# A change to a kernel

A Trainium2 kernel in raw Bass. Each change is traced through the code before it is run; then its result is given, and at the end why.

## The inputs

From the reference program:

~~~python
D_MODEL = 1024
BATCH = 1
SEQ = 256
DEPTH = 2
D_FF = 2816
EPS = 1e-6
Q_BLOCK = 128
NEG_INF = -1e30
MLA_HEADS = 8
MLA_NOPE_DIM = 64
MLA_ROPE_DIM = 32
MLA_V_DIM = 64
MLA_Q_RANK = 256
MLA_KV_RANK = 128
ROPE_BASE = 10000.0
DIFF_HEADS = 8
DIFF_HEAD_DIM = 32
POOL_WINDOWS = (2, 4, 8, 16)
POOL_GROUP = 128
POOL_WIDTH = POOL_GROUP * len(POOL_WINDOWS)
N_BRANCH = 3
BRANCH_WIDTH = 512
DIFF_QK = DIFF_HEADS * 2 * DIFF_HEAD_DIM
DIFF_V = DIFF_HEADS * 2 * DIFF_HEAD_DIM
GATE_WIDTH = N_BRANCH * D_MODEL
IN_SPLITS = (MLA_Q_RANK, MLA_KV_RANK, MLA_ROPE_DIM, DIFF_QK, DIFF_QK, DIFF_V, POOL_WIDTH, GATE_WIDTH)
IN_WIDTH = sum(IN_SPLITS)
SB_HEADS = 8
SB_HEAD_DIM = D_MODEL // SB_HEADS
SB_WIDTH = SB_HEADS * SB_HEAD_DIM
SB_BLOCK = 128
S5_WIDTH = D_MODEL // 2
S5_GROUP = 16
S5_GROUPS = S5_WIDTH // S5_GROUP
S5_STATE = 64
S5_DT_MIN = 1e-3
S5_DT_MAX = 1e-1
EVEN_IN = 4 * SB_WIDTH + 2 * S5_WIDTH
EVEN_MIX = SB_WIDTH + S5_WIDTH
GLA_HEADS = 4
GLA_KEY = D_MODEL // 2
def setup_inputs(seed=0):
    out = dict(first_inputs(seed))
    for name, value in second_inputs(seed + 1).items():
        if name != "x":
            out[name + "_2"] = value
    return out
def setup_inputs(seed=0):
    import zlib
    import numpy as np
    out = dict(_drawn_inputs(seed))
    spreads = {}
    factors = {'ffn1_norm': 3.031,
     'mla_q_norm': 8.0,
     'mla_kv_norm': 8.0,
     'pool_b': 5.53,
     'sb_q_norm_g_2': 8.0,
     'sb_k_norm_g_2': 8.0,
     's5_lambda_re_2': 64.0,
     's5_lambda_im_2': 32.856,
     's5_log_dt_2': 35.016,
     's5_b_re_2': 45.296,
     's5_b_im_2': 46.92,
     's5_c_re_2': 46.624,
     's5_c_im_2': 46.128,
     's5_b_glu_2': 25.773,
     'gla_o_norm_g_2': 17.35}
    for name, (base, spread) in spreads.items():
        noise = np.random.default_rng([zlib.crc32(name.encode()), seed]).standard_normal(out[name].shape)
        drawn = base * np.exp(spread * noise) if base else spread * noise
        out[name] = __import__('jax').numpy.asarray(drawn.astype(out[name].dtype))
    for name, factor in factors.items():
        out[name] = (out[name] * factor).astype(out[name].dtype)
    return out
~~~

## The kernel

This version passes the check below. Parts that the changes do not touch are left out, as marked.

~~~python
from contextlib import ExitStack
from itertools import accumulate
import numpy as np
import concourse.bass as bass
from concourse import mybir
ALU = mybir.AluOpType
ACT = mybir.ActivationFunctionType
AX = mybir.AxisListType
F32 = mybir.dt.float32
F32R = mybir.dt.float32r
I32 = mybir.dt.int32
P = 128
SEQ = 256
D = 1024
DT = D // P
# ... lines 16 to 19 left out
SLOT = 2048
# ... lines 21 to 25 left out
FC = 2 * P
FF_STEPS = D_FF // FC
HEADS = 8
NOPE, ROPE, VD = 64, 32, 64
QK = NOPE + ROPE
MLA_SCALE = QK ** -0.5
DH = 32
DIFF_SCALE = DH ** -0.5
# ... lines 34 to 36 left out
BR = 512
T_TRI, T_CAUSAL, T_STRICT, T_CHUNK = 0, 128, 512, 640
T_SEG, T_CNT, T_INVF, T_SIGN = 768, 1024, 1088, 1089
T_TIME, T_IDENT, T_WIDTH = 1090, 1346, 1474
V_N1, V_NM, V_N2, V_QN, V_KVN, V_SUB = 0, 8, 16, 24, 26, 27
# ... lines 42 to 44 left out
S_CQ, S_CKV, S_DQ, S_UQ, S_UKV, S_DK, S_DV, S_POOL, S_GATE = 0, 1, 2, 4, 5, 6, 8, 10, 12
S_BRANCH, S_OUT, MIX_SLOTS = 24, 30, 34
# ... lines 47 to 66 stand in the diff
TABLE_STEPS = (7, 8, 9)
TABLE_SLOTS = [3 * s + 2 for s in TABLE_STEPS]
LINE, ROOM = 8, 128
def below(rows):
    return (LINE - rows // 4) % ROOM
THREE, SQUARE, FULL, ENTRY = -64, 64, 0, 32
# ... lines 73 to 79 stand in the diff
ODD_AT = [below(FULL if G_V <= n < G_OUT else THREE) for n in range(ODD_SLOTS)]
FIRST_AT, APART_AT, LAST_AT = ffn_at((3, 6)), ffn_at(()), ffn_at(TABLE_SLOTS + [TABLE_SLOTS[1] + 1])
AT = (FIRST_AT + MIX_AT + APART_AT + (APART_AT + MIX_AT + APART_AT) * (DEPTH - 2) + APART_AT + MIX_AT + LAST_AT
# ... lines 83 to 87 left out
    def __init__(self, sem, base=0):
        self.sem, self.base = sem, base
    def __call__(self, count):
        return self.sem, self.base + count
class Core:
    def __init__(self, nc, ctx, weights):
# ... lines 94 to 100 left out
        self.tab = sb("table", [P, T_WIDTH])
        self.constants = sb("constants", [P, 2])
        self.eps, self.quarter = self.constants[:, 0:1], self.constants[:, 1:2]
        self.wh = sb("w_high", [P, RING, SLOT + ROOM], F32R)
        self.wl = sb("w_low", [P, RING, SLOT + ROOM], F32R)
        self.rstd = sb("rstd", [P, SEQ + 2])
        self.h = sb("resid", [P, DT, SEQ])
        self.x = sb("x", [P, 2, DT, SEQ], F32R)
        self.xh, self.xl = self.x[:, 0], self.x[:, 1]
        with ExitStack() as inner:
            self.parts = inner.enter_context(nc.sbuf_tensor("sum_parts", [P, 2, SEQ], F32R))
# ... lines 112 to 115 left out
        self.ones = sb("ones", [P, 5, P])
# ... lines 117 to 119 left out
        self.ps = ctx.enter_context(nc.psum_tensor("ps", [P, 8, 512], F32))
        self.landed = [self.sem(f"landed{j}") for j in range(RING)]
        self.hi_made, self.lo_made, self.done = self.sem("hi_made"), self.sem("lo_made"), self.sem("bank_filled")
        self.resid_done, self.sq_made, self.sum_made, self.mean_made, self.root_made, self.rstd_made = (
            self.sem(s) for s in ("resid_done", "sq_made", "sum_made", "mean_made", "root_made", "rstd_made"))
# ... lines 125 to 128 left out
        self.narrow = {}
# ... lines 130 to 133 left out
    def bank(self, b, width=512):
        return self.ps[:, b, 0:width]
    def halves(self, b):
        return self.ps[:, b, :].rearrange("p (a t) -> p a t", a=2)
# ... lines 138 to 159 left out
    def scale(self, n):
        return self.rstd[:, 0:SEQ].unsqueeze(1).to_broadcast([P, n, SEQ])
    def scale_column(self, t):
        return self.rstd[:, SEQ + t:SEQ + t + 1]
    def made(self, n):
        return PAIR_PARTS if n < 2 else PAIR_PARTS + THIRD_PARTS + n - 2
# ... lines 166 to 179 left out
    def split_low(self, dve, n):
# ... lines 181 to 187 left out
        gained, gain, f = self.narrow[n]
# ... lines 189 to 194 left out
        return self.narrow[n][2] if n in self.narrow and self.narrow[n][2] else SIZES[n]
# ... lines 196 to 198 left out
    def weights_at(self, n, kt, width):
        return (self.slot(w, n)[:, 0:kt * width].rearrange("p (k n) -> p k n", k=kt) for w in (self.wh, self.wl))
def exact3(pe, out, ah, al, bh, bl, start, stop):
    pe.matmul(out, ah, bh, start=start, stop=False, skip_group_check=True)
    pe.matmul(out, ah, bl, start=False, stop=False, skip_group_check=True)
    return pe.matmul(out, al, bh, start=False, stop=stop, skip_group_check=True)
# ... lines 205 to 207 left out
def four_columns(pe, out, w, x):
    for half in range(2):
        for q in range(4):
            k = 4 * half + q
            mm = pe.matmul(out[QUAD * q:QUAD * q + QUAD, :], w[:, k, :], x[:, k, :], start=(half == 0), stop=(half == 1),
                           skip_group_check=True)
    return mm
# ... lines 215 to 217 left out
        for n, bank in enumerate(banks):
# ... lines 219 to 226 left out
def project(c, pe, bank, n, kt, norm=None, tokens=False, width=FC, copies=None, midway={}):
    wh, wl = c.weights_at(n, kt, width)
# ... lines 229 to 237 left out
        xh, xl = (c.xh, c.xl) if copies is None or k >= COPIED else (copies[:, 0], copies[:, 1])
# ... lines 239 to 249 left out
def values_half(c, pe, banks, n, half, between=None):
    wh, wl = c.weights_at(n, DT // 2, 2 * FC)
    pe.wait_ge(c.lo_made, c.made(n))
    for i, bank in enumerate(banks):
# ... lines 254 to 264 left out
B_SUM, COPIED = 3, 1
class Norm:
    def __init__(self, c, i, gain, fed, tokens=None, bank=B_SUM):
        self.c, self.gain, self.fed, self.spare, self.bank = c, gain, fed, c.rt, bank
        self.turned = None if tokens is None else Tally(c.column_made, tokens)
        self.x_high, self.x_low = (Tally(s, 4 * (i - 1) + PIECES) for s in (c.xh_made, c.xl_made))
        self.squared = Tally(c.sq_made, 4 * i)
        self.summed, self.averaged = Tally(c.sum_made, i), Tally(c.mean_made, i)
# ... lines 273 to 311 left out
    def mean(self, pe):
        self.average(pe).then_inc(self.c.mean_made, 1)
# ... lines 314 to 322 left out
    def columns(self, dve):
        c = self.c
        for t in range(2):
            f = slice(t * P, (t + 1) * P)
            ins = dve.tensor_tensor_reduce(self.spare[:, f], c.rstd[:, f], c.tab[:, T_IDENT:T_IDENT + P], 1.0, 0.0, ALU.mult,
                                           ALU.add, c.rstd[:, SEQ + t:SEQ + t + 1])
        ins.then_inc(c.column_made, 1)
# ... lines 330 to 346 left out
    def mean(self, pe):
        pe.wait_ge(self.share_made, 1)
        super().mean(pe)
# ... lines 350 to 363 left out
    def mean(self, pe):
        c, e = self.c, self.e
        pe.wait_ge(e.sum_made, 1)
        pe.matmul(c.bank(B_SUM + 1, SEQ), c.ones[:, 0, :], e.sq[:, 2, :], start=True, stop=True).then_inc(c.mean_made, 1)
# ... lines 368 to 378 left out
    def columns(self, dve):
        c, e = self.c, self.e
        for t in range(2):
            f = slice(t * P, (t + 1) * P)
            ins = dve.tensor_tensor_reduce(e.mix[:, f], e.mix[:, f], c.tab[:, T_IDENT:T_IDENT + P], 1.0, 0.0, ALU.mult,
                                           ALU.add, e.turn[:, t:t + 1])
        c.dve_link(ins)
        dve.scalar_tensor_tensor(out=e.turn[:, 2:4], in0=e.turn[:, 0:2], scalar=EPS, in1=e.turn[:, 0:2], op0=ALU.mult,
                                 op1=ALU.mult)
        dve.reciprocal(c.rstd[:, SEQ:SEQ + 2], e.turn[:, 0:2]).then_inc(c.column_made, 1)
# ... lines 389 to 406 left out
        self.c, self.b, self.base, self.units = c, b, base, units
        self.norm, self.next, self.before, self.aside = norm, following, before, aside
# ... lines 409 to 411 left out
        self.filled = Tally(c.done, units)
    def scalar(self, act):
        c, b, base = self.c, self.b, self.base
# ... lines 415 to 448 left out
        c, b, base = self.c, self.b, self.base
        scale = c.scale(2)
# ... lines 451 to 499 left out
        c, b, base = self.c, self.b, self.base
# ... lines 501 to 546 left out
        c, b, base = self.c, self.b, self.base
# ... lines 548 to 572 left out
        c, b, base = self.c, self.b, self.base
        scale = c.scale(2)
# ... lines 575 to 614 left out
        c, b, base = self.c, self.b, self.base
# ... lines 616 to 678 left out
    for part in PI_PARTS:
        ln(dve.scalar_tensor_tensor(out=ang, in0=turns, scalar=-part, in1=ang, op0=ALU.mult, op1=ALU.add))
    ln(dve.tensor_scalar(ang, ang, PI_LOW, -PI_LOW, ALU.min, ALU.max))
class Setup(Nothing):
    def __init__(self, c, ctx, x, first, table, pos, vectors):
        self.c, self.x, self.first, self.table, self.pos, self.vectors, self.norm = c, x, first, table, pos, vectors, None
# ... lines 685 to 689 left out
        self.rows, self.weights = self.room[:, :, 0, :], self.room[:, :, 1:3, :]
# ... lines 691 to 700 left out
    def pair_high(self, act, b, which=slice(0, 2)):
        c = self.c
        act.activation(self.pair(c.wh, b, which), self.weights[:, b, which, :], ACT.Copy).then_inc(c.hi_made, 1)
    def pair_low(self, dve, b, which=slice(0, 2)):
# ... lines 705 to 725 left out
    def sync(self, sp):
# ... lines 727 to 731 left out
        for b, s in enumerate((self.half_in, c.landed[2])):
            half = slice(b * SLOT // 2, (b + 1) * SLOT // 2)
# ... lines 734 to 820 left out
            act.activation(c.sin[:, :], self.ang[:, :], ACT.Sin).then_inc(self.sines_made, 1)
            act.activation(c.cos[:, :], self.turns[:, :], ACT.Sin).then_inc(self.sines_made, 1)
# ... lines 823 to 830 stand in the diff
         + [(n, 0, "resid") for n in range(S_OUT, MIX_SLOTS)])
def unit_of(n, part=0):
    return next(u for u, x in enumerate(UNITS) if x[:2] == (n, part))
FIRST_KV, FIRST_PAIRED, FIRST_BRANCH = unit_of(S_UKV), unit_of(S_DK), unit_of(S_BRANCH)
def unit_bank(u):
    if FIRST_KV <= u < FIRST_KV + 3:
        return B_S + 1 + u - FIRST_KV
    if u == FIRST_KV + 3:
# ... lines 839 to 855 stand in the diff
    merged_low=4, x_copied=1)
class MixerBuffers:
    def __init__(self, c, ctx):
        sb = lambda n, shape, dt=F32: ctx.enter_context(c.nc.sbuf_tensor(f"mix_{n}", shape, dt))
        self.arena = sb("arena", [P, 10, SEQ])
        self.kr = sb("k_rope", [P, SEQ])
        self.q, self.k, self.v = sb("q", [P, HEADS, SEQ]), sb("k", [P, HEADS, SEQ]), sb("v", [P, 2, HEADS * VD])
        self.dq, self.dk, self.dv = sb("dq", [P, 4, SEQ]), sb("dk", [P, 4, SEQ]), sb("dv", [P, 2, BR])
        self.pp = sb("pool_in", [P, 4, PAD + SEQ])
        self.sc, self.pr = sb("scores", [P, 2, 3 * P]), sb("probs", [P, 2, 3 * P])
        self.bias = sb("bias", [P, 2, 3 * P])
        self.pt = sb("probs_t", [P, 2, 3 * P])
        self.mx, self.nm, self.rs, self.rr = (sb(n, [P, 4]) for n in ("max", "neg_max", "row_sum", "inv_sum"))
# ... lines 869 to 876 left out
class Mixer:
    def __init__(self, c, m, l, base, units, norm, following):
# ... lines 879 to 886 stand in the diff
        return self.m.bias[:, 0, 0:QUAD]
    def half_spread(self):
        return self.m.bias[:, 1, 0:P]
    def diff_root(self):
        return self.m.arena[:, 0, :]
    def gate(self, b, i):
# ... lines 893 to 898 stand in the diff
        c, m, t = self.c, self.m, self.t
        flat = m.arena[:, :, :].rearrange("p a t -> p (a t)")
        pa, pb = (flat[:, i * 4 * (PAD + SEQ):(i + 1) * 4 * (PAD + SEQ)].rearrange("p (g t) -> p g t", g=4)
                  for i in range(2))
        pool.wait_ge(*self.norm.x_low(4))
# ... lines 904 to 910 stand in the diff
            pool.tensor_scalar(m.bias[:, h % 2, :], c.dist[:, :], -SLOPES[h] / DIFF_SCALE, None,
                               ALU.mult).then_inc(t["bias_made"].sem, 1)
        make_bias(0)
        make_bias(1)
        pool.wait_ge(*t["q_roped"](1))
# ... lines 916 to 918 left out
        pool.wait_ge(*t["read_d"](emptied(unit_of(S_POOL + 1))))
# ... lines 920 to 925 left out
        for h in range(2, HEADS):
            make_bias(h)
# ... lines 928 to 934 stand in the diff
            c.split_high(act, base + n + RING)
        def evac(u):
            n, part, _ = UNITS[u]
            bank = unit_bank(u)
            act.wait_ge(*self.filled(u))
# ... lines 940 to 949 left out
            ins.then_inc(t["read_a"].sem, 1)
        def tanh(n):
            act.wait_ge(*t["read_d"](emptied(unit_of(n))))
            act.activation(self.gate_of(n), self.gate_of(n), ACT.Tanh, scale=0.5).then_inc(t["gated"].sem, 1)
        def exps(a):
            maps, scale = (1, MLA_SCALE) if a < HEADS else (2, DIFF_SCALE)
            act.wait_ge(*t["max_made"](a + 1))
            if a:
                act.wait_ge(*t["turned"](a))
            for mm in range(maps):
                for j, cols in enumerate((slice(0, P), slice(P, 3 * P))):
                    i = 2 * mm + j
                    ins = act.activation(m.pr[:, mm, cols], m.sc[:, mm, cols], ACT.Exp, bias=m.nm[:, i:i + 1], scale=scale,
                                         accum_out=m.rs[:, i:i + 1])
            ins.then_inc(t["exped"].sem, 1)
        def copy_turned(a):
            act.wait_ge(*t["turned"](a + 1))
            if a >= 2:
                act.wait_ge(*t["pv_done"](a - 1))
            act.activation(m.pt[:, a % 2, :], c.bank(B_T, 3 * P), ACT.Copy).then_inc(t["turned_copied"].sem, 1)
        def diff_square(p):
            act.wait_ge(*t["o_read"](HEADS // 2 + p + 1))
            act.activation(m.dq[:, p, :], od[:, p, :], ACT.Square).then_inc(t["d_sq"].sem, 1)
        def out_high(p):
            act.wait_ge(*t["pv_done"](2 * p + 2))
# ... lines 975 to 993 stand in the diff
        for p in range(4):
            evac(unit_of(S_UKV, p))
        after(S_UQ)
# ... lines 997 to 999 left out
        act.wait_ge(*self.norm.turned(1))
# ... lines 1001 to 1020 left out
        def merged_high(i):
            act.wait_ge(*t["merged"](i + 5))
            o = m.yh[:, 2 * i:2 * i + 2, :] if i < 2 else m.ph[:, 2 * i - 4:2 * i - 2, :]
            act.activation(o, self.merged(i), ACT.Copy).then_inc(t["merged_high"].sem, 1)
        for n in range(S_BRANCH, S_OUT):
            if n == S_BRANCH:
                act.preload_act_table(ACT.Sqrt)
                act.wait_ge(*t["d_step"](2))
                act.activation(self.diff_root(), c.bank(B_SUMS, SEQ), ACT.Sqrt, bias=c.eps[:, 0:1], scale=1.0 / (2 * DH)).then_inc(t["d_step"].sem, 1)
# ... lines 1030 to 1033 left out
            if n == S_BRANCH + 1:
                act.wait_ge(*t["d_step"](6))
                act.activation(m.yh[:, 4:8, :], m.dk[:, :, :], ACT.Copy).then_inc(t["d_step"].sem, 1)
# ... lines 1037 to 1041 left out
            self.next.square(act, b)
        after(MIX_SLOTS - 1)
# ... lines 1044 to 1050 stand in the diff
                  for i in range(2))
        cqh, cql, kvh, kvl = m.yh[:, 4:6], m.yl[:, 4:6], m.yh[:, 6:7], m.yl[:, 6:7]
        od = m.v[:, :, :].rearrange("p t (a n) -> p (t a) n", n=SEQ)
        def after(n):
            c.split_low(dve, base + n + RING)
        def evac(n):
# ... lines 1057 to 1069 stand in the diff
            elif n >= S_GATE:
                o = self.gate_of(n)
            else:
                i = 2 * (n - S_POOL)
                o = m.pp[:, i:i + 2, PAD:]
            dve.tensor_tensor(o, ps, c.scale(2), ALU.mult).then_inc(t["read_d"].sem, 1)
        def turned(r, rc, x, cos, sin):
            swap = [(i + ROPE // 2) % ROPE for i in range(ROPE)]
            ln(dve.stream_shuffle(r, x, swap))
            ln(dve.tensor_tensor(rc, x, cos, ALU.mult))
            ln(dve.tensor_tensor(r, r, sin, ALU.mult))
# ... lines 1081 to 1098 left out
        def normalise(a):
            diff = a >= HEADS
            pr, rr = m.pr, m.rr
# ... lines 1102 to 1118 left out
        def take_out(a):
# ... lines 1120 to 1122 left out
            if a < HEADS:
                dve.wait_ge(*t["o_high"](p + 1))
                dve.tensor_tensor(m.yl[:, p, :], c.bank(B_O, SEQ), m.yh[:, p, :].bitcast(F32),
                                  ALU.subtract).then_inc(t["o_read"].sem, 1)
            else:
                dve.wait_ge(*t["pv_done"](a + 1))
                dve.tensor_copy(od[:, p - HEADS // 2, :], c.bank(B_O, SEQ)).then_inc(t["o_read"].sem, 1)
        def halves():
            sums, spread, ones = self.half_sums(), self.half_spread(), m.bias[:, 0, QUAD:QUAD + 2]
            for i in range(2):
                rows = slice(P // 2 * i, P // 2 * i + P // 2)
                for x in range(2):
                    dve.memset(sums[rows, QUAD // 2 * x:QUAD // 2 * x + QUAD // 2], float(i == x))
            firsts = c.tab[:, T_IDENT:T_IDENT + P].rearrange("p (g two i) -> p two i g", two=2, i=QUAD // 2)[:, :, 0, :]
            ln(dve.tensor_reduce(ones, firsts, AX.X, ALU.add))
            dve.tensor_copy(spread.rearrange("p (two f) -> p two f", two=2),
                            ones.unsqueeze(2).to_broadcast([P, 2, P // 2])).then_inc(t["d_step"].sem, 1)
        def pool_average(g):
            s = (pa, pb)[g % 2]
            dve.wait_ge(*t["pool_step"](4))
            ln(dve.tensor_tensor(s[:, g, PAD:2 * PAD], s[:, g, PAD:2 * PAD], c.tab[:, T_CNT + PAD * g:T_CNT + PAD * g + PAD],
# ... lines 1144 to 1192 stand in the diff
        after(S_UKV)
        dve.wait_ge(*t["lam_exp"](1))
        ln(dve.tensor_tensor(m.nlam[:, :], m.lam_s[:, 1:2], m.lam_s[:, 0:1], ALU.subtract))
        dve.tensor_tensor(m.nlam[:, :], m.nlam[:, :], V[:, V_INIT:V_INIT + 1], ALU.subtract).then_inc(t["lam_made"].sem, 1)
# ... lines 1197 to 1224 left out
        for n in range(S_BRANCH, S_OUT):
            b, half = BRANCH_ORDER[(n - S_BRANCH) // 2], (n - S_BRANCH) % 2
# ... lines 1227 to 1232 left out
                                         op1=ALU.mult).then_inc(t["read_d"].sem, 1)
# ... lines 1234 to 1255 left out
        for n in range(S_OUT, MIX_SLOTS):
            u, b = unit_of(n), n - S_OUT
            h = c.h[:, 2 * b:2 * b + 2, :]
            dve.wait_ge(*self.filled(u))
# ... lines 1260 to 1265 left out
        after(MIX_SLOTS - 1)
    def tensor(self, pe):
# ... lines 1268 to 1274 stand in the diff
            v = bank_user(u)
            if v is not None:
                kind = UNITS[v][2]
                pe.wait_ge(*(self.resid(emptied(v) - 1) if kind == "resid" else t["read_a" if kind == "act" else "read_d"](emptied(v))))
            return unit_bank(u)
        def plain(n, norm=None, midway={}):
            u = unit_of(n)
            b = bank_free(u)
            if n == FROM_COPIES[0]:
                pe.wait_ge(*t["x_copied"](1))
            project(c, pe, b, base + n, DT, norm=norm, copies=m.copies if n in FROM_COPIES else None,
                    midway=midway).then_inc(c.done, 1)
        def half_slot(n):
            half = n - S_DV
            units = [unit_of(n + 1 - half, i) for i in range(2)]
# ... lines 1290 to 1296 stand in the diff
            for q, o, k in blocks:
                for g in range(4):
                    pair, r = (a + g) // 2, slice(NOPE * (g % 2), NOPE * (g % 2) + NOPE)
# ... lines 1300 to 1323 left out
            mm.then_inc(t["turned"].sem, 1)
# ... lines 1325 to 1354 left out
        def out_part(n, kks):
            u = unit_of(n)
            b = bank_free(u) if kks[0] == 0 else unit_bank(u)
            wh, wl = c.weights_at(base + n, DT, FC)
            pe.wait_ge(c.lo_made, c.made(base + n))
            for kk in kks:
                if n == S_OUT and kk % 2 == 0:
                    pe.wait_ge(*t["merged_low"](kk // 2 + 1))
                xh, xl = (m.yh[:, kk, :], m.yl[:, kk, :]) if kk < 4 else (m.ph[:, kk - 4, :], m.pl[:, kk - 4, :])
                for i in range(2):
                    f = slice(i * P, (i + 1) * P)
# ... lines 1366 to 1398 stand in the diff
        wh, wl = c.weights_at(n, 2, HEADS * QK)
        for p in range(3):
            b = bank_free(unit_of(S_UQ, p))
# ... lines 1402 to 1406 left out
            mm.then_inc(c.done, 1)
        n = base + S_UKV
        pe.wait_ge(c.lo_made, c.made(n))
        wh, wl = (c.slot(w, n) for w in (c.wh, c.wl))
        for p in range(2):
# ... lines 1412 to 1415 left out
            mm.then_inc(c.done, 1)
# ... lines 1417 to 1442 left out
        for n in range(S_BRANCH, S_OUT):
            b = BRANCH_ORDER[(n - S_BRANCH) // 2]
            wh, wl = c.weights_at(base + n, 4, BR)
# ... lines 1446 to 1465 left out
SB_HEADS, SB_DIM = 8, 128
# ... lines 1467 to 1470 left out
UT = S5_W // P
E_FINAL, E_NORM, E_QG, E_KG, E_RE, E_IM, E_DT = 0, 8, 16, 17, 18, 34, 50
E_D, E_BG, O_NORM, O_BG, O_G = 66, 70, 74, 82, 86
# ... lines 1474 to 1481 left out
class Parameters:
    def __init__(self, s5, vec, small, cc, turned, sems):
        self.s5, self.vec, self.cc, self.turned = s5, vec, cc, turned
# ... lines 1485 to 1497 left out
    def angles(self, eng, ln):
        E, T = self.vec, S5_TILES
# ... lines 1500 to 1519 left out
    def coefficient(self, eng, ln):
        E, T = self.vec, S5_TILES
        re, im = E[:, E_RE:E_RE + T], E[:, E_IM:E_IM + T]
        mul = lambda o, u, v: ln(eng.tensor_tensor(o, u, v, ALU.mult))
        add = lambda o, u, v: ln(eng.tensor_tensor(o, u, v, ALU.add))
# ... lines 1525 to 1574 left out
QK_SLOTS, PAIRS = 8, SB_HEADS // 2
# ... lines 1576 to 1578 left out
def even_unit(n, part=0):
# ... lines 1580 to 1594 left out
        self.za, self.rot = sb("za", [P, 8, SEQ]), sb("s5_rot", [P, 4 * SEQ])
        self.decay, self.turn, self.gain = sb("decay", [P, S5_TILES]), sb("turn", [P, S5_TILES]), sb("gain", [P, DT])
# ... lines 1597 to 1600 left out
        self.ident, self.mask = sb("ident", [P, P], F32R), sb("mask", [P, 2, P], F32R)
# ... lines 1602 to 1615 left out
        self.turned = flat(self.za[:, 0:4, :]).rearrange("p (c t n) -> p c t n", c=2, t=S5_TILES)
# ... lines 1617 to 1739 left out
class Even:
    def __init__(self, c, e, base, units, norm, following):
        self.c, self.e, self.base, self.units, self.norm, self.next = c, e, base, units, norm, following
        self.resid = Tally(c.resid_done, 4 * 6)
        sem = lambda n: c.sem(f"even_{n}")
        self.read_a, self.read_d = sem("bank_read_act"), sem("bank_read_dve")
# ... lines 1746 to 1753 left out
    def filled(self, u):
        halves = sum(u >= even_unit(n) for n in (A_V, A_V + 2))
        return self.c.done, self.units + u + halves + 1
    def emptied(self, u):
        kind, count = EVEN_UNITS[u][2], even_emptied(u)
        return {"act": (self.read_a, count), "dve": (self.read_d, count), "resid": self.resid(count)}[kind]
# ... lines 1760 to 1770 left out
        banks = slice(3, 5) if b in (1, 3, 7) else slice(6, 8)
# ... lines 1772 to 1795 left out
    def scalar(self, act):
        c, e, base = self.c, self.e, self.base
        E = e.vec
        def after(n):
            c.split_high(act, base + n + RING)
# ... lines 1801 to 1823 left out
        def columns(j):
            t, gain = (e.q, e.qg) if j < 4 else (e.k, E[:, E_KG:E_KG + 1])
            act.wait_ge(self.q_wide, j + 1)
            act.activation(t[:, 2 * (j % 4):2 * (j % 4) + 2, :], self.wide(j).rearrange("p (h t) -> p h t", h=2), ACT.Copy,
                           scale=gain[:, 0:1]).then_inc(self.q_n, 1)
# ... lines 1829 to 1904 left out
        c, e, base = self.c, self.e, self.base
        E, ln = e.vec, c.dve_link
        def after(n):
            c.split_low(dve, base + n + RING)
        def evac(n):
            u = even_unit(n)
            dve.wait_ge(*self.filled(u))
            if n < A_ZA:
                o = (e.u[:, 2 * n:2 * n + 2, :] if n < A_ZB else self.z(n)).rearrange("p a (two k) -> p a two k", two=2)
                dve.tensor_tensor(o, c.halves(even_bank(u)).rearrange("p a (k two) -> p a two k", two=2),
                                  c.scale(2).rearrange("p a (k two) -> p a two k", two=2), ALU.mult).then_inc(self.read_d, 1)
            else:
                dve.tensor_tensor(self.z(n), c.halves(even_bank(u)), c.scale(2), ALU.mult).then_inc(self.read_d, 1)
# ... lines 1918 to 2032 left out
    def tensor(self, pe):
        c, e, base = self.c, self.e, self.base
        E = e.vec
        def bank_free(u):
            if u == A_IN_AMID:
                pe.wait_ge(*self.norm.fed(3))
            elif u >= 3:
                pe.wait_ge(*self.emptied(u - 3))
            return even_bank(u)
# ... lines 2042 to 2207 left out
        self.c, self.o, self.E, self.base, self.norm, self.out = c, o, E, base, norm, out
        c.narrow[base + G_R] = c.dist[:, 0:DT * QUAD].rearrange("p (k n) -> p k n", k=DT), norm.gain, 0
        self.before = Tally(c.resid_done, 4 * 6)
        sem = lambda n: c.sem(f"odd_{n}")
        self.read_a, self.read_d, self.added = sem("bank_read_act"), sem("bank_read_dve"), sem("out_added")
# ... lines 2213 to 2219 left out
    def filled(self, n):
        return self.c.done, FILLED[self.base + n]
    def filled_half(self, n):
        return self.c.done, FILLED[self.base + n - (n - G_V) % 2 + 1] - 1 + (n - G_V) % 2
    def emptied(self, n):
        return {"act": self.read_a, "dve": self.read_d, "add": self.added}[odd_by(n)], odd_emptied(n)
# ... lines 2226 to 2243 left out
        c, o, base, E = self.c, self.o, self.base, self.E
        H, every = GLA_HEADS, self.every
        def after(n):
            c.split_high(act, base + n + RING)
        def evac(n):
            i, t = (n - G_V) % 2, o.v if n < G_Z else o.z
            f = slice(2 * FC * ((n - G_V) // 2 % 2), 2 * FC * ((n - G_V) // 2 % 2) + 2 * FC)
            act.wait_ge(*self.filled_half(n))
            act.activation(t[:, i, f], c.bank(odd_bank(n)), ACT.Copy if n < G_Z else ACT.Silu,
                           scale=c.scale_column(i)).then_inc(self.read_a, 1)
# ... lines 2254 to 2322 left out
        c, o, base, E = self.c, self.o, self.base, self.E
        H, every, chunks, ln = GLA_HEADS, self.every, self.chunks, c.dve_link
        q, k, x, a, g, e1, kd, kx, sc = o.q, o.k, o.x, o.a, o.g, o.e1, o.kd, o.kx, o.sc
        def after(n):
            c.split_low(dve, base + n + RING)
        def evac(n):
            dve.wait_ge(*self.filled(n))
            bank = odd_bank(n)
            if n == G_R:
                dve.tensor_tensor(o.r[:, :], c.bank(bank, SEQ), c.rstd[:, 0:SEQ], ALU.mult).then_inc(self.read_d, 1)
                return
            t, i = (q, G_Q.index(n)) if n in G_Q else (k, n - G_K)
            dve.tensor_tensor(t[:, 2 * i:2 * i + 2, :], c.halves(bank), c.scale(2), ALU.mult).then_inc(self.read_d, 1)
# ... lines 2336 to 2434 left out
        c, o, base, E = self.c, self.o, self.base, self.E
        H = GLA_HEADS
        q, k, v, sc, sz, kd, kx = o.q, o.k, o.v, o.sc, o.sz, o.kd, o.kx
        ident = c.tab[:, T_IDENT:T_IDENT + P]
        def bank_free(n):
            if n >= 3:
                pe.wait_ge(*self.emptied(n - 3))
            else:
                pe.wait_ge(*self.before(6 + n))
            return odd_bank(n)
# ... lines 2445 to 2562 left out
def model_kernel(nc, x, first, pos, table, weights, vectors, second, out):
    with ExitStack() as ctx:
# ... lines 2565 to 2569 left out
        gain = lambda at: c.vec[:, at:at + DT]
# ... lines 2571 to 2584 left out
        setup.norm, norms[0].rows, norms[0].share_made = norms[0], setup.rows, setup.share_made
# ... lines 2586 to 2639 left out
def tiles(w, cols):
    k, n = w.shape
    return w.reshape(k // P, P, n // cols, cols).transpose(2, 1, 0, 3).reshape(n // cols, P, -1)
def half_tiles(w, cols):
    t = tiles(w, cols)
    return t.reshape(len(t), P, 2, -1).transpose(0, 2, 1, 3).reshape(2 * len(t), P, -1)
def slots(parts):
    parts = [a for p in parts for a in p]
    out = np.zeros((len(parts), P, SLOT), np.float32)
    for n, a in enumerate(parts):
        out[n, :, :a.shape[-1]] = a
    return out
# ... lines 2652 to 2656 left out
def ffn_slots(gate, up, down):
    down = down.reshape(FF_STEPS, 2, P, D).transpose(0, 2, 1, 3).reshape(FF_STEPS, P, -1)
    out = np.zeros((FF_SLOTS, P, SLOT), np.float32)
    for at, parts in ((gate_at, tiles(gate, FC)), (up_at, tiles(up, FC)), (down_at, down)):
        for s, part in enumerate(parts):
            out[at(s)] = part
    return out
# ... lines 2664 to 2674 stand in the diff
def rows(v):
    return v.reshape(-1, P).T
# ... lines 2677 to 2691 left out
def shape_table():
# ... lines 2693 to 2702 left out
    half = ROPE // 2
# ... lines 2704 to 2711 left out
    return slots([tiles(x, FC) for x in (u, zb, za, q, k)] + [half_tiles(v, 2 * FC), tiles(w_glu, S5_W), tiles(w_out, P)])
# ... lines 2713 to 2726 left out
    for part, (bs, cs) in enumerate((("s5_b_re_2", "s5_c_re_2"), ("s5_b_im_2", "s5_c_im_2"))):
# ... lines 2728 to 2774 left out
~~~

## The check

Each version is built for the chip and then run in the instruction-level simulator with its race detector on. The run must end, and the outputs must be finite and agree with the reference within bounds. A version can fail by a data race, a semaphore race, a deadlock, NaN or inf, wrong values, a read of memory that it has not written, or a refusal by the build. The simulator fills memory that was never written with NaN and refuses most reads of bytes that still belong to an earlier tile.

## Change 1, to the kernel above

~~~diff
--- before.py
+++ after.py
@@ -47,20 +47,20 @@
 A_U, A_ZB, A_ZA, A_Q, A_K, A_V, A_GLU, A_OUT, EVEN_SLOTS = 0, 2, 4, 8, 12, 16, 20, 21, 29
 G_R, G_Q, G_K, G_V, G_Z, G_OUT, ODD_SLOTS = 2, (0, 1), 3, 5, 9, 13, 17
 QUAD = 32
-KV_RANK = 128
+Q_RANK, KV_RANK = 256, 128
 EVEN_K = 12
 EVEN_OUT = EVEN_K * P
 FF_FILLS = [1] * (FF_SLOTS - 1) + [4]
 FF_TILES, SLOT_TILES = 2 * FF_STEPS, SLOT // FC
 FF_ENDS = [(FF_TILES * (p + 1) - 1) // SLOT_TILES for p in range(4)]
 APART_FILLS = [1] * (2 * FF_STEPS) + [2 if m in FF_ENDS and m < LAST else 1 for m in range(FF_STEPS)]
-MIX_FILLS = [{S_UQ: 3, S_UKV: 4}.get(n, 2 if n == S_DV + 1 or S_BRANCH <= n < S_OUT else 1) for n in range(MIX_SLOTS)]
+MIX_FILLS = [{S_CKV: 2, S_UQ: 3, S_UKV: 4}.get(n, 2 if n == S_DV + 1 or S_BRANCH <= n < S_OUT else 1) for n in range(MIX_SLOTS)]
 EVEN_FILLS = [2 if n in (A_V + 1, A_V + 3, A_GLU) else 1 for n in range(EVEN_SLOTS)]
 ODD_FILLS = [2 if n in (G_V + 1, G_V + 3, G_Z + 1, G_Z + 3, ODD_SLOTS - 1) else 1 for n in range(ODD_SLOTS)]
 FF_UNITS, MIX_UNITS = sum(FF_FILLS), sum(MIX_FILLS)
 FILLED = list(accumulate((APART_FILLS + MIX_FILLS + APART_FILLS) * (DEPTH - 1) + APART_FILLS + MIX_FILLS + FF_FILLS
                          + EVEN_FILLS + ODD_FILLS))
-MIX_SIZE = {S_CKV: DT * (KV_RANK + QUAD), S_UQ: 2 * HEADS * QK, S_UKV: HEADS * (NOPE + VD)}
+MIX_SIZE = {S_UQ: 2 * HEADS * QK, S_UKV: HEADS * (NOPE + VD)}
 SIZES = (([SLOT] * FF_SLOTS + [MIX_SIZE.get(n, SLOT) for n in range(MIX_SLOTS)] + [SLOT] * FF_SLOTS) * DEPTH
          + [EVEN_OUT if n >= A_OUT else SLOT for n in range(EVEN_SLOTS)]
          + [DT * QUAD if n == G_R else SLOT for n in range(ODD_SLOTS)])
@@ -73,7 +73,7 @@
 MIX_ENTRIES, EVEN_ENTRIES = (S_UQ, S_BRANCH + 2), (A_GLU,)
 def ffn_at(entries):
     return [below(ENTRY if n in entries else THREE) for n in range(FF_SLOTS)]
-MIX_AT = [below(FULL if S_DV <= n < S_POOL else ENTRY if n in MIX_ENTRIES else THREE)
+MIX_AT = [below(FULL if n < S_DQ or S_DV <= n < S_POOL else ENTRY if n in MIX_ENTRIES else THREE)
           for n in range(MIX_SLOTS)]
 EVEN_AT = [below(SQUARE if A_Q <= n < A_V else FULL if A_V <= n < A_GLU else ENTRY if n in EVEN_ENTRIES else THREE)
            for n in range(EVEN_SLOTS)]
@@ -823,8 +823,9 @@
 FROM_COPIES = [n for n in range(S_GATE, S_BRANCH - 1) if n != S_GATE + 2]
 BRANCH_ORDER = (0, 2, 1)
 GATE_ORDER = (2, 0, 1)
-B_S, B_POOL, B_T, B_O, B_SUMS, B_SPREAD = 2, 4, 6, 7, 3, 4
-UNITS = ([(n, 0, "dve") for n in range(S_UQ)] + [(S_UQ, p, "act") for p in range(3)]
+B_S, B_POOL, B_T, B_O, B_SUMS, B_SPREAD, B_DQ = 2, 4, 6, 7, 3, 4, 4
+LATENTS = Q_RANK + KV_RANK + ROPE
+UNITS = ([(S_CQ, 0, None), (S_CKV, 0, "act"), (S_CKV, 1, "dve")] + [(n, 0, "dve") for n in range(S_DQ, S_UQ)] + [(S_UQ, p, "act") for p in range(3)]
          + [(S_UKV, p, "act") for p in range(4)] + [(n, 0, "dve") for n in range(S_DK, S_DV)]
          + [(S_DV, 0, None), (S_DV + 1, 0, "act"), (S_DV + 1, 1, "act")] + [(n, 0, "dve") for n in range(S_POOL, S_BRANCH)]
          + [(n, p, "dve") for n in range(S_BRANCH, S_OUT) for p in range(2)]
@@ -839,17 +840,19 @@
         return 1
     if UNITS[u][2] is None:
         return None
+    if UNITS[u][0] == S_DQ + 1:
+        return B_DQ
     whole = sum(x[2] is not None for x in UNITS[FIRST_PAIRED:u])
     if FIRST_PAIRED <= u < FIRST_BRANCH:
         return whole % 2
-    return (u + 2) % 3 if u >= FIRST_BRANCH else u % 3
+    return (u + 1) % 3 if u >= FIRST_BRANCH else (u - 1) % 3
 def bank_user(u):
     return next((v for v in range(u - 1, -1, -1) if unit_bank(v) == unit_bank(u)), None)
 def emptied(u):
     return sum(x[2] == UNITS[u][2] for x in UNITS[:u + 1])
 MIX_SEMS = dict(
-    read_a=emptied(unit_of(S_DV + 1, 1)), read_d=emptied(unit_of(S_OUT - 1, 1)), latent_sq=3, latent_sum=1, latent_rt=1,
-    latent_n=3, latent_hi=2, latent_lo=2, latent_diag=1, latent_wide=1, fold_made=2, krope_step=4, q_roped=1,
+    read_a=emptied(unit_of(S_DV + 1, 1)), read_d=emptied(unit_of(S_OUT - 1, 1)), latent_sq=2, latent_sum=1, latent_rt=1,
+    latent_scale=1, latent_turned=1, latent_hi=2, latent_lo=2, krope_step=2, q_roped=1,
     scored=16, scores_read=16, max_made=16, exped=16, probs_made=16, turned=16, turned_copied=16, pv_done=16, o_high=4,
     o_read=8, bias_made=8, lam_sum=1, lam_exp=1, lam_made=2, pool_zero=3, pool_step=4, pool_avg=4, pool_w=1, pool_y=4,
     pool_h=1, pool_l=1, gated=S_BRANCH - S_GATE, d_sq=4, d_step=8, merged=8, merged_high=4,
@@ -879,8 +882,8 @@
         self.c, self.m, self.base, self.units, self.norm, self.next = c, m, base, units, norm, following
         self.resid = following.fed
         self.t = {n: Tally(m.sems[n], l * MIX_SEMS[n]) for n in MIX_SEMS}
-        self.fold = m.pt[:, 1, 0:P]
-        c.narrow[base + S_CKV] = m.pt[:, 0, 0:DT * QUAD].rearrange("p (k n) -> p k n", k=DT), norm.gain, DT * KV_RANK
+        self.rows = m.arena[:, 2:6, :].rearrange("p (x a) t -> p x (a t)", x=2)
+        self.squares = (m.arena[:, 0, :], m.arena[:, 1, 0:KV_RANK]), (m.arena[:, 6, :], m.arena[:, 7, 0:KV_RANK])
     def filled(self, u):
         return self.c.done, self.units + u + 1
     def half_sums(self):
@@ -893,6 +896,12 @@
         return (self.m.q, self.m.k, self.c.sq)[b][:, 2 * i:2 * i + 2, :]
     def merged(self, i):
         return self.m.q[:, 2 * i:2 * i + 2, :]
+    def latent_bank(self, x):
+        return self.c.bank(unit_bank(unit_of(S_CKV, x)))
+    def key_columns(self, x):
+        return self.latent_bank(x)[:, LATENTS - ROPE:LATENTS].unsqueeze(1).to_broadcast([P, P // ROPE, ROPE])
+    def key_rows(self, x):
+        return self.rows[:, x, Q_RANK + KV_RANK:].rearrange("p (g i) -> p g i", i=ROPE)
     def gate_of(self, n):
         return self.gate(GATE_ORDER[(n - S_GATE) // 4], (n - S_GATE) % 4)
     def gpsimd(self, pool):
@@ -904,7 +913,7 @@
         for part, x in enumerate((c.xh, c.xl)):
             ins = pool.tensor_scalar(m.copies[:, part], x[:, 0:COPIED, :].bitcast(F32), 1.0, None, ALU.mult)
         ins.then_inc(t["x_copied"].sem, 1)
-        pool.wait_ge(*t["krope_step"](4))
+        pool.wait_ge(*t["krope_step"](2))
         def make_bias(h):
             if h >= 2:
                 pool.wait_ge(*t["scores_read"](HEADS + h - 1))
@@ -928,7 +937,6 @@
     def scalar(self, act):
         c, m, t, base = self.c, self.m, self.t, self.base
         V = c.vec
-        cq, ckv, nrm = m.arena[:, 0:2], m.arena[:, 2:3], m.arena[:, 3:6]
         cqh, kvh = m.yh[:, 4:6], m.yh[:, 6:7]
         od = m.v[:, :, :].rearrange("p t (a n) -> p (t a) n", n=SEQ)
         def after(n):
@@ -975,19 +983,28 @@
             act.activation(m.yh[:, p, :], c.bank(B_O, SEQ), ACT.Copy).then_inc(t["o_high"].sem, 1)
         after(S_CQ)
         self.norm.root(act)
+        for x in range(2):
+            act.wait_ge(*self.filled(unit_of(S_CKV, x)))
+            for j, (cols, n) in enumerate(((slice(0, Q_RANK), Q_RANK), (slice(Q_RANK, LATENTS - ROPE), KV_RANK))):
+                ins = act.activation(self.squares[x][j], self.latent_bank(x)[:, cols], ACT.Square, scale=float(n ** -0.5),
+                                     accum_out=m.rs[:, 2 * x + j:2 * x + j + 1])
+            ins.then_inc(t["latent_sq"].sem, 1)
         after(S_CKV)
-        act.wait_ge(*t["read_d"](2))
-        act.activation(nrm[:, 0:2, :], cq[:, :, :], ACT.Square).then_inc(t["latent_sq"].sem, 1)
-        act.activation(nrm[:, 2, :], ckv[:, 0, :], ACT.Square).then_inc(t["latent_sq"].sem, 1)
         act.wait_ge(*t["latent_sum"](1))
-        act.activation(m.rs[:, :], c.bank(B_T, 4), ACT.Sqrt, bias=c.eps[:, 0:1]).then_inc(t["latent_rt"].sem, 1)
+        act.activation(m.rs[:, :], m.rs[:, :], ACT.Sqrt, bias=c.eps[:, 0:1]).then_inc(t["latent_rt"].sem, 1)
+        act.wait_ge(*t["latent_scale"](1))
+        act.activation(self.rows[:, 0, 0:Q_RANK], self.latent_bank(0)[:, 0:Q_RANK], ACT.Copy, scale=m.rr[:, 0:1])
+        act.activation(self.rows[:, 0, Q_RANK:LATENTS - ROPE], self.latent_bank(0)[:, Q_RANK:LATENTS - ROPE], ACT.Copy,
+                       scale=m.rr[:, 1:2])
+        act.activation(self.key_rows(0), self.key_columns(0), ACT.Copy, scale=c.scale_column(0)).then_inc(t["read_a"].sem, 1)
         act.preload_act_table(ACT.Exp)
         after(S_DQ)
-        act.wait_ge(*t["latent_n"](3))
-        act.activation(cqh[:, :, :], nrm[:, 0:2, :], ACT.Copy).then_inc(t["latent_hi"].sem, 1)
-        act.activation(kvh[:, 0, :], nrm[:, 2, :], ACT.Copy).then_inc(t["latent_hi"].sem, 1)
-        act.wait_ge(*t["krope_step"](3))
-        act.activation(m.kr[:, :], c.bank(B_O, SEQ), ACT.Copy).then_inc(t["krope_step"].sem, 1)
+        act.wait_ge(*t["latent_turned"](1))
+        for i in range(2):
+            ins = act.activation(cqh[:, i, :], c.halves(B_T)[:, i, :], ACT.Copy, scale=V[:, V_QN + i:V_QN + i + 1])
+        ins.then_inc(t["latent_hi"].sem, 1)
+        act.activation(kvh[:, 0, :], c.halves(B_O)[:, 0, :], ACT.Copy, scale=V[:, V_KVN:V_KVN + 1]).then_inc(t["latent_hi"].sem, 1)
+        act.activation(m.kr[:, :], c.halves(B_O)[:, 1, :], ACT.Copy).then_inc(t["krope_step"].sem, 1)
         after(S_DQ + 1)
         for p in range(3):
             evac(unit_of(S_UQ, p))
@@ -1044,7 +1061,6 @@
     def vector(self, dve):
         c, m, t, base = self.c, self.m, self.t, self.base
         V, ln = c.vec, c.dve_link
-        cq, ckv, nrm = m.arena[:, 0:2], m.arena[:, 2:3], m.arena[:, 3:6]
         rot, rcos = m.arena[:, 6:8], m.arena[:, 8:10]
         flat = m.arena[:, :, :].rearrange("p a t -> p (a t)")
         pa, pb = (flat[:, i * 4 * (PAD + SEQ):(i + 1) * 4 * (PAD + SEQ)].rearrange("p (g t) -> p g t", g=4)
@@ -1057,13 +1073,7 @@
             u = unit_of(n)
             ps = c.halves(unit_bank(u))
             dve.wait_ge(*self.filled(u))
-            if n == S_CKV:
-                dve.tensor_tensor(m.kr[:, :], ps[:, 1, :], c.rstd[:, 0:SEQ], ALU.mult).then_inc(t["krope_step"].sem, 1)
-                dve.tensor_tensor(ckv[:, 0, :], ps[:, 0, :], c.rstd[:, 0:SEQ], ALU.mult).then_inc(t["read_d"].sem, 1)
-                return
-            if n == S_CQ:
-                o = cq[:, :, :]
-            elif n < S_UQ:
+            if n < S_UQ:
                 o = m.dq[:, 2 * (n - S_DQ):2 * (n - S_DQ) + 2, :]
             elif n < S_DV:
                 o = m.dk[:, 2 * (n - S_DK):2 * (n - S_DK) + 2, :]
@@ -1144,49 +1154,50 @@
                                  ALU.mult))
             dve.scalar_tensor_tensor(out=m.pp[:, g, PAD:], in0=s[:, g, PAD:], scalar=1.0 / POOL_W[g], in1=m.pp[:, g, PAD:],
                                      op0=ALU.mult, op1=ALU.subtract).then_inc(t["pool_avg"].sem, 1)
-        summed = m.pt[:, 0, DT * QUAD:DT * QUAD + QUAD]
-        dve.tensor_reduce(summed, c.tab[:, T_IDENT:T_IDENT + P].rearrange("p (g i) -> p i g", i=QUAD), AX.X,
-                          ALU.add).then_inc(t["fold_made"].sem, 1)
-        dve.wait_ge(*t["fold_made"](1))
-        dve.tensor_copy(self.fold.rearrange("p (g i) -> p g i", i=QUAD),
-                        summed.unsqueeze(1).to_broadcast([P, 4, QUAD])).then_inc(t["fold_made"].sem, 1)
         ln(dve.tensor_tensor(m.lam_p[:, :, :], V[:, V_LAM:V_LAM + 64].rearrange("p (a d) -> p a d", a=2),
                              V[:, V_LAM + 64:V_LAM + 128].rearrange("p (a d) -> p a d", a=2), ALU.mult))
         dve.tensor_reduce(m.lam_s[:, :], m.lam_p[:, :, :], AX.X, ALU.add).then_inc(t["lam_sum"].sem, 1)
         dve.tensor_tensor(m.subl[:, :], V[:, V_SUB:V_SUB + 1], V[:, V_INIT + 1:V_INIT + 2], ALU.mult).then_inc(t["lam_made"].sem, 1)
         self.norm.reciprocal(dve)
-        evac(S_CQ)
-        evac(S_CKV)
-        after(S_CQ)
+        self.norm.columns(dve)
+        dve.wait_ge(*self.norm.turned(1))
         dve.wait_ge(*t["latent_sq"](2))
-        dve.tensor_tensor(nrm[:, 0, :], nrm[:, 0, :], nrm[:, 1, :], ALU.add).then_inc(t["latent_sq"].sem, 1)
-        after(S_CKV)
+        for x in range(2):
+            ins = dve.tensor_scalar(m.rs[:, 2 * x:2 * x + 2], m.rs[:, 2 * x:2 * x + 2], c.scale_column(x), c.scale_column(x),
+                                    ALU.mult, ALU.mult)
+        ins.then_inc(t["latent_sum"].sem, 1)
         dve.wait_ge(*t["latent_rt"](1))
         ln(dve.reciprocal(m.rr[:, :], m.rs[:, :]))
-        dve.tensor_tensor(rot[:, :, :].rearrange("p a t -> p (a t)").rearrange("p (a t) -> p a t", a=4),
-                          c.tab[:, T_IDENT:T_IDENT + P].unsqueeze(1).to_broadcast([P, 4, P]),
-                          m.rr[:, :].unsqueeze(2).to_broadcast([P, 4, P]), ALU.mult).then_inc(t["latent_diag"].sem, 1)
+        for x in range(2):
+            ins = dve.tensor_scalar(m.rr[:, 2 * x:2 * x + 2], m.rr[:, 2 * x:2 * x + 2], c.scale_column(x), None, ALU.mult)
+        ins.then_inc(t["latent_scale"].sem, 1)
+        dve.wait_ge(*t["latent_scale"](1))
+        dve.wait_ge(*self.filled(unit_of(S_CKV, 1)))
+        dve.tensor_scalar(self.rows[:, 1, 0:Q_RANK], self.latent_bank(1)[:, 0:Q_RANK], m.rr[:, 2:3], None, ALU.mult)
+        dve.tensor_scalar(self.rows[:, 1, Q_RANK:LATENTS - ROPE], self.latent_bank(1)[:, Q_RANK:LATENTS - ROPE],
+                          m.rr[:, 3:4], None, ALU.mult)
+        dve.tensor_scalar(self.key_rows(1), self.key_columns(1), c.scale_column(1), None, ALU.mult).then_inc(t["read_d"].sem, 1)
+        after(S_CQ)
+        after(S_CKV)
+        evac(S_DQ)
+        dve.wait_ge(*t["latent_hi"](1))
+        for i in range(2):
+            ins = dve.scalar_tensor_tensor(out=cql[:, i, :], in0=c.halves(B_T)[:, i, :], scalar=V[:, V_QN + i:V_QN + i + 1],
+                                           in1=cqh[:, i, :].bitcast(F32), op0=ALU.mult, op1=ALU.subtract)
+        ins.then_inc(t["latent_lo"].sem, 1)
+        dve.wait_ge(*t["latent_hi"](2))
         dve.wait_ge(*t["krope_step"](1))
+        dve.scalar_tensor_tensor(out=kvl[:, 0, :], in0=c.halves(B_O)[:, 0, :], scalar=V[:, V_KVN:V_KVN + 1],
+                                 in1=kvh[:, 0, :].bitcast(F32), op0=ALU.mult, op1=ALU.subtract).then_inc(t["latent_lo"].sem, 1)
+        after(S_DQ)
         turned(rcos[:, 1, :], rcos[:, 0, :], m.kr[:, :], c.cos[:, :], c.sin[:, :])
         dve.tensor_tensor(m.kr[:, :], rcos[:, 0, :], rcos[:, 1, :], ALU.add).then_inc(t["krope_step"].sem, 1)
-        dve.wait_ge(*t["latent_wide"](1))
-        for i in range(2):
-            dve.scalar_tensor_tensor(out=nrm[:, i, :], in0=cq[:, i, :], scalar=V[:, V_QN + i:V_QN + i + 1],
-                                     in1=c.halves(B_T)[:, 0, :], op0=ALU.mult, op1=ALU.mult).then_inc(t["latent_n"].sem, 1)
-        dve.scalar_tensor_tensor(out=nrm[:, 2, :], in0=ckv[:, 0, :], scalar=V[:, V_KVN:V_KVN + 1],
-                                 in1=c.halves(B_T)[:, 1, :], op0=ALU.mult, op1=ALU.mult).then_inc(t["latent_n"].sem, 1)
-        evac(S_DQ)
-        dve.wait_ge(*t["latent_hi"](2))
-        dve.tensor_tensor(cql[:, :, :], nrm[:, 0:2, :], cqh[:, :, :].bitcast(F32), ALU.subtract).then_inc(t["latent_lo"].sem, 1)
-        dve.tensor_tensor(kvl[:, 0, :], nrm[:, 2, :], kvh[:, 0, :].bitcast(F32), ALU.subtract).then_inc(t["latent_lo"].sem, 1)
-        self.norm.columns(dve)
-        after(S_DQ)
         evac(S_DQ + 1)
         after(S_DQ + 1)
         q_rope = m.arena[:, 0:2]
         both = lambda x: x[:, :].unsqueeze(1).to_broadcast([P, 2, SEQ])
         dve.wait_ge(*t["read_a"](emptied(unit_of(S_UQ, 0))))
-        dve.wait_ge(*t["krope_step"](4))
+        dve.wait_ge(*t["krope_step"](2))
         turned(rot[:, :, :], rcos[:, :, :], q_rope, both(c.cos), both(c.sin))
         dve.tensor_tensor(m.q[:, HEADS // 2:HEADS // 2 + 2, :], rcos[:, :, :], rot[:, :, :], ALU.add).then_inc(t["q_roped"].sem, 1)
         after(S_UQ)
@@ -1268,7 +1279,6 @@
         c, m, t, base = self.c, self.m, self.t, self.base
         V = c.vec
         ident = c.tab[:, T_IDENT:T_IDENT + P]
-        nrm, rot = m.arena[:, 3:6], m.arena[:, 6:8]
         cqh, cql, kvh, kvl = m.yh[:, 4:6], m.yl[:, 4:6], m.yh[:, 6:7], m.yl[:, 6:7]
         od = m.v[:, :, :].rearrange("p t (a n) -> p (t a) n", n=SEQ)
         def bank_free(u):
@@ -1290,7 +1300,7 @@
             values_half(c, pe, (unit_bank(u) if half else bank_free(u) for u in units), base + n, half)
         def four_scores(a):
             pe.wait_ge(*t["q_roped"](1))
-            pe.wait_ge(*t["krope_step"](4))
+            pe.wait_ge(*t["krope_step"](2))
             if a:
                 pe.wait_ge(*t["scores_read"](a))
             blocks = ((slice(0, P), slice(0, P), slice(0, P)), (slice(P, SEQ), slice(P, 3 * P), slice(0, SEQ)))
@@ -1366,33 +1376,36 @@
                     mm = exact3(pe, c.halves(b)[:, i, :], wh[:, kk, f], wl[:, kk, f], xh, xl,
                                 kk == 0 and i == 0, kk == DT - 1)
             return mm
-        plain(S_CQ, norm=self.norm)
-        n, u = base + S_CKV, unit_of(S_CKV)
-        b = bank_free(u)
-        wh, wl = c.weights_at(n, DT, KV_RANK)
-        pe.wait_ge(c.lo_made, c.made(n))
-        for kk in range(DT):
-            exact3(pe, c.halves(b)[:, 0, :], wh[:, kk, :], wl[:, kk, :], c.xh[:, kk, :], c.xl[:, kk, :], kk == 0, kk == DT - 1)
-        self.norm.mean(pe)
-        four_columns(pe, c.halves(b)[:, 1, :], c.narrow[n][0], c.h).then_inc(c.done, 1)
-        def latent_sums():
-            pe.wait_ge(*t["latent_sq"](3))
-            for i, part in enumerate((0, 2)):
+        def latents(n):
+            half = n - S_CQ
+            banks = [unit_bank(u) if half else bank_free(u) for u in (unit_of(S_CKV, 0), unit_of(S_CKV, 1))]
+            wh, wl = c.weights_at(base + n, DT // 2, 2 * FC)
+            pe.wait_ge(c.lo_made, c.made(base + n))
+            for k in range(DT // 2):
+                kk = half * DT // 2 + k
+                if kk % 2 == 0:
+                    pe.wait_ge(*self.norm.x_low(kk // 2 + 1))
+                if kk == DT - 1:
+                    self.norm.mean(pe)
                 for x in range(2):
-                    mm = pe.matmul(c.bank(B_T)[:, 2 * i + x:2 * i + x + 1], nrm[:, part, x * P:(x + 1) * P],
-                                   c.ones[:, 1 + i, 0:1], start=True, stop=True)
-            mm.then_inc(t["latent_sum"].sem, 1)
-        def latent_factors():
-            pe.wait_ge(*t["latent_diag"](1))
-            pe.matmul(c.bank(B_T), c.ones[:, 3, :], rot[:, :, :].rearrange("p a t -> p (a t)"), start=True,
-                      stop=True).then_inc(t["latent_wide"].sem, 1)
-        def key_sum():
-            pe.wait_ge(*t["fold_made"](2))
-            pe.wait_ge(*t["krope_step"](2))
-            pe.matmul(c.bank(B_O, SEQ), self.fold, m.kr[:, :], start=True, stop=True).then_inc(t["krope_step"].sem, 1)
+                    s = slice(x * P, (x + 1) * P)
+                    mm = exact3(pe, c.bank(banks[x], LATENTS), c.xh[:, kk, s], c.xl[:, kk, s], wh[:, k, 0:LATENTS],
+                                wl[:, k, 0:LATENTS], kk == 0, kk == DT - 1)
+                    if kk == DT - 1:
+                        mm.then_inc(c.done, 1)
+            if not half:
+                mm.then_inc(c.done, 1)
+        def latent_turn():
+            pe.wait_ge(*t["read_a"](emptied(unit_of(S_CKV, 0))))
+            pe.wait_ge(*t["read_d"](emptied(unit_of(S_CKV, 1))))
+            for x in range(2):
+                for j in range(4):
+                    mm = pe.transpose(c.halves(B_T + j // 2)[:, j % 2, x * P:(x + 1) * P], self.rows[:, x, j * P:(j + 1) * P], ident)
+            mm.then_inc(t["latent_turned"].sem, 1)
+        latents(S_CQ)
+        latents(S_CKV)
         plain(S_DQ)
-        latent_sums()
-        plain(S_DQ + 1, midway={3: latent_factors, 6: key_sum})
+        plain(S_DQ + 1, midway={3: latent_turn})
         n = base + S_UQ
         pe.wait_ge(c.lo_made, c.made(n))
         pe.wait_ge(*t["latent_lo"](2))
@@ -2664,11 +2677,12 @@
 def mixer_slots(w_in, w_uq, w_ukv, w_branch, w_out):
     cut = np.cumsum((0, 256, KV_RANK + ROPE, 512, 512, 512, 512))
     cq, ckv, dq, dk, dv, pool = (w_in[:, a:b] for a, b in zip(cut, cut[1:]))
-    ckv = np.concatenate([tiles(ckv[:, 0:KV_RANK], KV_RANK), tiles(ckv[:, KV_RANK:], ROPE)], 2)
+    latents = np.zeros((D, 2 * FC), np.float32)
+    latents[:, 0:cut[2]] = np.concatenate([cq, ckv], 1)
     by_part = lambda w, a: np.concatenate([x.reshape(len(w), -1) for x in np.split(w.reshape(len(w), HEADS, -1), [a], 2)], 1)
     uq = np.roll(by_part(w_uq, NOPE), HEADS * ROPE, 1)
     gate = [w_in[:, cut[-1] + D * b:cut[-1] + D * (b + 1)] for b in GATE_ORDER]
-    return slots([tiles(cq, FC), ckv, tiles(dq, FC), tiles(uq, HEADS * QK),
+    return slots([half_tiles(latents, 2 * FC), tiles(dq, FC), tiles(uq, HEADS * QK),
                   tiles(by_part(w_ukv, NOPE), HEADS * P),
                   tiles(dk, FC), half_tiles(dv, BR), tiles(pool, FC)] + [tiles(g, FC) for g in gate]
                  + [tiles(w_branch[b], BR) for b in BRANCH_ORDER] + [tiles(w_out, FC)])
~~~

### Trace

1. The hunks, in order.
- Constants: `Q_RANK`; `MIX_FILLS[S_CKV]=2`; `MIX_SIZE` loses S_CKV.
- `MIX_AT`: FULL for slots 0 and 1.
- `UNITS`, `unit_bank`, `MIX_SEMS`: one more unit, S_DQ+1 in bank 4, new semaphore totals.
- Mixer: `rows` in arena 2:6, `squares` in arena 0, 1, 6, 7; the narrow copy and fold in `m.pt` go.
- gpsimd: waits `krope_step` 2.
- scalar: squares with `accum_out` to `m.rs`, sqrt, rows of half 0, evacuation of banks 6 and 7.
- vector: `columns` early, scaling of rs and rr, rows of half 1, low parts, rope.
- tensor: `latents`, `latent_turn`.
- Host: one 512-wide latent matrix in two slots.

2. Units. u0 (CQ, None), u1 (CKV 0, act), u2 (CKV 1, dve), u3 DQ, u4 DQ+1, u5..7 UQ, u8..11 UKV. By `(u - 1) % 3`: u1=0, u2=1, u3=2, u5=1, u6=2, u7=0; u4=4; u8,9,10=3,4,5; u11=1. UQ had 1, 2, 0 before at u4..6, so it is unchanged. Branch units shift by one and `(u + 1) % 3` cancels that. u0 returns None and matches no bank.

3. Do the fills agree? Half 0 of `latents` increments `done` once. Half 1 increments only at kk=7, once for each x. Total 3 against fills 1+2. `filled(u1)` is units+2 and `filled(u2)` is units+3. At units+2, bank 0 is complete while PE still writes bank 1, and ACT reads bank 0 only. Counts agree.

4. Weights. `latents[:, 0:cut[2]]` with cut[2]=256+160=416 takes cq and ckv. `tiles` gives (1,128,4096), and `half_tiles` two slots of 2048. `weights_at(..., 4, 512)` reads k=0..3, and kk=0..3 then 4..7 match. Output is 416 fp32 columns, inside one 512-column bank. Stationary `xh[:, kk, s]` has 128 tokens. `below(0)`=8, and 8+2048 is under 2176. The first start is at kk=0 for each bank, and later kk accumulate, including across slots. Sound.

5. Are banks free? Banks 0 and 1 have no earlier mixer user, so `bank_free` waits for nothing. Bank 1 used to be touched after x_low(4), and now after x_low(1). The preceding feed-forward's banks are in left-out lines, so no finding can rest there. Bank 4 is taken after all x_low. Later, u5 waits u2's read_d(1), u6 waits read_d(2), u7 waits read_a(1). Bank 4's next user u9 finds u4 through `bank_user`; its loop lines are left out.

6. Is `c.rstd` safe for `columns` straight after `reciprocal`? The Trainium skill's VectorE page says the drain alone does not make a same-engine read-after-write safe. The old code followed `reciprocal` with `evac(S_CQ)`, whose only wait is `filled`, which does not count the reciprocal, yet it read `c.scale(2)`. That order is therefore settled inside `reciprocal`, in left-out lines. The column results are covered by `wait_ge(*self.norm.turned(1))`.

7. Statistics chain. Square with scale n^-0.5 accumulates the mean of raw squares: rs[0,1] for x=0, rs[2,3] for x=1. DVE waits latent_sq(2), multiplies by r twice, and signals latent_sum. ACT computes sqrt(+eps) and signals latent_rt. DVE takes the reciprocal under `ln`, then times r, signals latent_scale and waits on it itself. ACT waits it too. The math gives r/sqrt(r²·mean+eps), as wanted. The increment sits on the later of two instructions of an engine whose queue the skill's PSUM page calls strict FIFO.

8. Rows. `rows` is [P,2,512]. Columns 0:256, 256:384 and 384:512 are all written before read: key_rows is [P,4,32] from a 32-column broadcast. Half 0 is ACT from bank 0; half 1 is DVE from bank 1, after ACT finished bank 1 under latent_sq(2). No same-bank overlap. PE waits read_a(1) and read_d(1), each attached to the third write.

9. `latent_turn`. j=0,1 go to bank 6, j=2 to bank 7 half 0, j=3 to bank 7 half 1. Each is a single fp32 transpose with no accumulation, so the cleared bits cost nothing. The open DQ+1 group is in bank 4, untouched. ACT reads bank 6 and signals latent_hi 1; DVE reads bank 6 only after that, while ACT reads bank 7. DVE waits latent_hi(2) and krope_step(1) before bank 7. Each `scalar_tensor_tensor` has one PSUM input. Closed.

10. Semaphore totals per layer: latent_sq 2, sum 1, rt 1, scale 1, turned 1, hi 2, lo 2. krope_step takes ACT 1 then DVE 1, the second after a wait on the first. read_a begins with u1 and read_d with u2, then u3. All equal `MIX_SEMS`.

11. Deadlock? PE at DQ+1 needs its low half. RING is not printed, but DVE's `after(S_CQ)` and `after(S_CKV)` precede its wait for latent_hi, so slots up to RING+1 are made before DVE depends on the turn. The rows need only CKV's fills and the mean, which PE issues at kk=7 before either. ACT's `after(S_DQ)` needs DQ's fill, which PE gives before the turn. No cycle appears.

12. Arena reuse. ACT writes squares in 0, 1, 6, 7. Arena 0:2 next takes UQ rope from ACT; arena 6:8 is written by DVE after read_a of UQ 0. PE's reads of rows precede UQ's fills, and pool waits q_roped before taking the arena. The fold and narrow copy in `m.pt` have no printed reader left; `self.narrow` still serves G_R.

13. The printed lines show no fault. The riskiest new access is the two-engine reading of banks 1, 6 and 7, closed by latent_sq(2), latent_hi(1), latent_hi(2) and krope_step(1). The residual risk is the earlier write of bank 1 and the handover of bank 4. A pass is expected.

Verdict before the run: it passes the check (chance of passing: 77 in 100).

### Result

The version passed the check. It also gave the right result on a Trainium2 chip.

## Why change 1 passed

A near version failed with a data race:

~~~text
RaceCondition: Single-core race (core 0)
READ(rstd) without proper synchronization with prior op WRITE(rstd) which is DVE instruction #146, but this READ is only synchronized with DVE instructions through #145.
Prior Instruction I-2833 : DVE TENSOR_TENSOR_REDUCE wait:S[rstd_made]>=2 out=[dt.float32@rms_set:[[256, 128], [1, 128]], dt.float32@rstd_set+256:[[258, 128], [1, 1]]] in=[dt.float32@rstd_set:[[258, 128], [1, 128]], dt.float32@table_set+1346:[[1474, 128], [1, 128]], 0, 1] isa_opcode=174 verify=True op_name=TENSOR_TENSOR_REDUCE rd1_en=True subdim=0 shape=CustomDveShape.TTSS imm2=0.0 row=1 perf_max=0 stateful=False 
[cut]
~~~

From that version to this one:

~~~diff
--- before.py
+++ after.py
@@ -1161,4 +1161,5 @@
         self.norm.reciprocal(dve)
         self.norm.columns(dve)
+        dve.wait_ge(*self.norm.turned(1))
         dve.wait_ge(*t["latent_sq"](2))
         for x in range(2):
@@ -1180,13 +1181,14 @@
         after(S_CKV)
         evac(S_DQ)
-        dve.wait_ge(*t["latent_hi"](2))
+        dve.wait_ge(*t["latent_hi"](1))
         for i in range(2):
             ins = dve.scalar_tensor_tensor(out=cql[:, i, :], in0=c.halves(B_T)[:, i, :], scalar=V[:, V_QN + i:V_QN + i + 1],
                                            in1=cqh[:, i, :].bitcast(F32), op0=ALU.mult, op1=ALU.subtract)
         ins.then_inc(t["latent_lo"].sem, 1)
+        dve.wait_ge(*t["latent_hi"](2))
+        dve.wait_ge(*t["krope_step"](1))
         dve.scalar_tensor_tensor(out=kvl[:, 0, :], in0=c.halves(B_O)[:, 0, :], scalar=V[:, V_KVN:V_KVN + 1],
                                  in1=kvh[:, 0, :].bitcast(F32), op0=ALU.mult, op1=ALU.subtract).then_inc(t["latent_lo"].sem, 1)
         after(S_DQ)
-        dve.wait_ge(*t["krope_step"](1))
         turned(rcos[:, 1, :], rcos[:, 0, :], m.kr[:, :], c.cos[:, :], c.sin[:, :])
         dve.tensor_tensor(m.kr[:, :], rcos[:, 0, :], rcos[:, 1, :], ALU.add).then_inc(t["krope_step"].sem, 1)
~~~

The easiest place to break was the move of `self.norm.columns(dve)` to just before the first use of its result. `columns` writes `c.rstd[:, SEQ + t:SEQ + t + 1]`, and the next DVE computation multiplies `m.rs` by `c.scale_column(x)`, the same bytes. The wait between them in both versions, `dve.wait_ge(*t["latent_sq"](2))`, counts ACT's work and says nothing of DVE's own writes.

The deciding rule is in the message and on the VectorE skill page: program order on one engine does not make a read after a write safe. The page reports a `[P,1]` value used as the next op's per-partition scalar being read stale on trn2.

The near version lacked `dve.wait_ge(*self.norm.turned(1))`. Its message names I-2833, DVE #146, writing `rstd_set+256`, the column of t=0, with the reader synchronised only through #145. The reader is cut off; it is likely the first `tensor_scalar` with `c.scale_column(0)`. In this version the second reduction increments `column_made` and the added wait meets that count, so both columns are complete. ACT reads `c.scale_column(0)` only after `latent_scale`, which follows from the same chain. The simulator and the chip run both accept this version.

The trace in hindsight. The forecast was right. Step 6 decided it: it found that the drain gives no safe same-engine read and named `wait_ge(*self.norm.turned(1))` as the cover for the columns. Step 6 left the order between `reciprocal` and `columns` to left-out lines; the message shows the reduction carrying `wait:S[rstd_made]>=2`. Step 5 left the earlier use of bank 1 and the loop of bank 4's next user to left-out lines, and step 11 worked without the value of RING. The pass showed no race or deadlock there in the version run. Step 13 ranked the shared PSUM banks as the riskiest access, while the near version's reported failure was in `rstd`.

To carry over. When a change moves the producer of a per-partition scalar next to its first reader on the Vector engine, check for a wait that covers the producer, such as one on its own semaphore, or an explicit drain between them; a wait on another engine's count, as `latent_sq(2)` here, does not supply it where that engine has not itself waited for the producer.
